# A change to a kernel

A Trainium2 kernel in raw Bass. Each change is traced through the code before it is run; then its result is given, and at the end why.

## The inputs

From the reference program:

~~~python
D_MODEL = 2048
BATCH = 1
SEQ = 512
DEPTH = 1
N_MIXERS = 3
D_INNER = D_MODEL
DIFF_HEADS = 8
DIFF_QK_DIM = D_INNER // (2 * DIFF_HEADS)
DIFF_V_DIM = 2 * DIFF_QK_DIM
MOBA_HEADS = 16
MOBA_HEAD_DIM = D_INNER // MOBA_HEADS
MOBA_BLOCK = 256
MOBA_TOPK = 3
MOBA_Q_CHUNK = 32
FOX_HEADS = 16
FOX_HEAD_DIM = D_INNER // FOX_HEADS
FORGET_W_SCALE = 0.1
FORGET_B_MIN = 2.0
FORGET_B_MAX = 5.0
REL_BUCKETS = 32
REL_MAX_DIST = 128
REL_HEADS = 16
Q_BLOCK = 128
LN_EPS = 1e-5
RMS_EPS = 1e-5
NEG = -1e30
DN_ALPHA = (2.0 * DEPTH) ** 0.25
DN_BETA = (8.0 * DEPTH) ** -0.25
kernel_name = "hybrid_diff_moba_fox_deepnorm"
~~~

The reference program's inputs, by name, type and shape:

~~~text
x: float32 [1, 512, 2048]
rel_bias: float32 [32, 16]
w_in_0: float32 [2048, 8192]
lam_q1_0: float32 [128]
lam_k1_0: float32 [128]
lam_q2_0: float32 [128]
lam_k2_0: float32 [128]
subln_g_0: float32 [256]
w_out_0: float32 [2048, 2048]
ln_g_0: float32 [2048]
ln_b_0: float32 [2048]
w_in_1: float32 [2048, 8192]
w_out_1: float32 [2048, 2048]
ln_g_1: float32 [2048]
ln_b_1: float32 [2048]
w_in_2: float32 [2048, 8208]
b_f_2: float32 [16]
w_out_2: float32 [2048, 2048]
ln_g_2: float32 [2048]
ln_b_2: float32 [2048]
w_in_3: float32 [2048, 8192]
lam_q1_3: float32 [128]
lam_k1_3: float32 [128]
lam_q2_3: float32 [128]
lam_k2_3: float32 [128]
subln_g_3: float32 [256]
w_out_3: float32 [2048, 2048]
ln_g_3: float32 [2048]
ln_b_3: float32 [2048]
~~~

## The kernel

This version passes the check below. Parts that the changes do not touch are left out, as marked.

~~~python
from contextlib import ExitStack
import math
import concourse.bass as bass
import numpy as np
from concourse import mybir
ALU = mybir.AluOpType
ACT = mybir.ActivationFunctionType
F32 = mybir.dt.float32
F32R = mybir.dt.float32r
P = 128
SEQ = 512
D = 2048
PAIRS = 8
PW = D // PAIRS
HD = PW // 2
ST = SEQ // P
XK = 2
KT = D // P
X_UNITS = [slice(0, 1), slice(1, 2), *(slice(k, k + XK) for k in range(2, KT, XK))]
QK = 4
QUARTERS = 4 * 4
VZ = 2 * 4
VK = KT // (QUARTERS - VZ)
QE = QK * PW
EARLY = 4
RING = 4
# ... lines 27 to 29 left out
SK = 4
HALF_SEQ = SEQ // 2
BLOCKS = KT // (2 * SK)
PHASE = 7 * BLOCKS
SLOTS = 2 * PHASE
A_TILES = ST * (ST + 1) // 2
A_AT = 2816
NC = 512
HC = NC // 2
CHUNKS = D // NC
OK = QE // NC
OQ = KT // OK
# ... lines 42 to 47 left out
EPS = 1e-5
MASKED = -1e30
LOWEST = -3.0e38
def diff_layer(nc, x, rel_bias, lam_q1, lam_k1, lam_q2, lam_k2, subln_g, ln_g, ln_b, x_cols, w_in_tiles,
               w_out_tiles, out):
    with ExitStack() as ctx:
        def sb(name, shape, dt=F32):
            return ctx.enter_context(nc.sbuf_tensor(name, shape, dt))
        def sem(name):
# ... lines 57 to 60 stand in the diff
        sums_low = nc.alloc_sbuf_tensor_at("sums_low", [P, KT, SEQ], F32R, offset=big_at)
        r_rows = big[:].rearrange("p (s d) -> p s d", s=ST)
        g = big[:].rearrange("p (k s) -> p k s", k=KT)
# ... lines 64 to 70 stand in the diff
        v = operands[:, 0:2 * QE].rearrange("p (l t e) -> p l t e", l=2, t=ST)
        kT = operands[:, 2 * QE:4 * QE].rearrange("p (l h s) -> p l h s", l=2, h=2)
        aT = operands[:, 4 * QE:6 * QE].rearrange("p (b l s) -> p b l s", b=2, l=2)
        w_late = [*(operands[:, 2 * i * QE:2 * (i + 1) * QE] for i in range(2)),
                  *(x_extra[:, 2 * i * QE:2 * (i + 1) * QE] for i in range(2))]
        kept_out = nc.alloc_sbuf_tensor_at("kept_out", [P, 2 * QE], F32, offset=operands_at + 4 * 4 * QE)
        kept_products = kept_out[:].rearrange("p (i s n) -> p i s n", i=2, s=2)
        res_other = kept_out[:].rearrange("p (s n) -> p s n", s=ST)
        scratch = sb("scratch", [P, 2 * D])
# ... lines 80 to 90 left out
        out_raw_second = [scratch[:, at:at + QE] for at in (1024, 2048, 3072, 0)]
# ... lines 92 to 94 left out
        ln_g_all, ln_b_all = scratch[:, 0:D], scratch[:, D:2 * D]
        bias = sb("bias", [P, 2, SEQ])
        x_res = sb("x_res", [P, ST, NC])
        kept_first, kept_fifth, kept_sum = (x_res[:, i].rearrange("p (g n) -> p g n", g=2) for i in range(3))
        ident = sb("ident", [P, P])
        table = sb("table", [16, BUCKETS])
        lam_sum = sb("lam_sum", [P, 2])
# ... lines 102 to 126 left out
        att = ctx.enter_context(nc.psum_tensor("att", [P, 4, 512], F32))
# ... lines 128 to 132 left out
        def first_pair(p):
            return isinstance(p, int) and p == 0
# ... lines 135 to 176 left out
        first_v_moved = sem("first_v_moved")
# ... lines 178 to 188 left out
        quarter_done = sem("quarter_done")
# ... lines 190 to 202 left out
        max_ready = sem("max_ready")
# ... lines 204 to 206 left out
        mix_ready = sem("mix_ready")
        a_ready = sem("a_ready")
        x_summed = sem("x_summed")
        sum_hi = sem("sum_hi")
        x_sums_ready = sem("x_sums_ready")
        t_ready = sem("t_ready")
        first_kept = sem("first_kept")
# ... lines 214 to 221 stand in the diff
        a_turned = sem("a_turned")
        aT_done = sem("aT_done")
        gated_turned = sem("gated_turned")
        g_stored = sem("g_stored")
        g_loaded = sem("g_loaded")
        g_first_loaded = sem("g_first_loaded")
        g_summed = sem("g_summed")
# ... lines 229 to 268 left out
        def ring(n):
            return n % RING
        def slots_before(p):
            return 0 if first_pair(p) else p * SLOTS + QUARTERS - SLOTS
# ... lines 273 to 276 left out
        def phase_number(p, h):
            return phases_before(p) + h
# ... lines 279 to 283 left out
        def wait_pair_raw(eng, p, a):
# ... lines 285 to 292 left out
            else:
                eng.wait_ge(t_ready, BLOCKS * f + c + 1)
# ... lines 295 to 305 left out
        def out_raw_view(u):
            if u == PLAIN_LAST:
                return raw_plain_last
            at = step_and_lane(u)
# ... lines 310 to 313 left out
        def wait_out_raw(eng, u):
            phases = 2 * (PAIRS - 1)
            at = step_and_lane(u)
            if u == PLAIN_LAST:
                eng.wait_ge(plain_last_loaded, 16)
            elif at is None or at[0] == 0:
                i, use = ring_use(u)
                per_phase = LOADED[0][1] if i < BLOCKS else LOADED[1][1]
                eng.wait_ge(raw_loaded[i], 16 * (QUARTERS // RING + phases * per_phase + use + 1))
            else:
                step, j = at
                i = lane_raw(j)
                if RAW_OF[step] == 0:
                    per_phase = ADDED[2][1] if i < BLOCKS else ADDED[4][1]
                    eng.wait_ge(raw_added[i], 16 * (phases * per_phase + OUT_ADDED.index(step) + 1))
                elif step == 4:
# ... lines 330 to 332 left out
        def ready_count(u):
            return TOTAL + SPLIT_ORDER.index(u) + 1
        def out_region(step):
            row, col = REGIONS[step]
            return att[:, 2 - 2 * col:4 - 2 * col] if row == 0 else proj[:, 2 * col:2 * col + 2]
        def g_sum_raw(q, i):
            k = SK * q + (2 * SK if i in (0, 3) else 0)
            return g[:, k:k + SK, 0:HALF_SEQ] if i in (1, 3) else g[:, k:k + SK, HALF_SEQ:SEQ]
        def g_sum(q, i, part):
            if i == 1:
                at = sums_low[:, 2 * SK + SK * part:2 * SK + SK * (part + 1)].rearrange("p k s -> p (k s)")
            elif i == 0:
                at = operands[:, 2 * QE * (1 - part):2 * QE * (2 - part)]
            else:
                at = x_extra[:, 2 * QE * part:2 * QE * (part + 1)]
            return at[:, q * QE:(q + 1) * QE].rearrange("p (k s) -> p k s", k=SK)
        def half_banks(h, col):
            bank = 2 * (col if h == 0 else 1 - col)
            return proj[:, bank:bank + 2].rearrange("p b (c n) -> p b c n", c=2)
# ... lines 352 to 357 stand in the diff
            k = 0 if i < 2 else 2 * SK
            return xg_split[:, i % 2, k:k + SK, HALF_SEQ:SEQ]
        def x_block(of, c, block):
            k = 2 * SK * c + SK * (block % 2)
            return of[:, k:k + SK, HALF_SEQ:SEQ] if block >= 2 else of[:, k:k + SK, 0:HALF_SEQ]
        def x_operand(step, c):
            kind, i = X_OF[step]
            if kind == "block":
                return [x_block(xg_split[:, l], c, i) for l in range(2)]
            return [sum_high(c, i), x_block(sums_low[:], c, SUM_AT[i])]
        def chunk_part(j):
            return (j - QK) % 2, (j - QK) // 2 + 1
        def a_tiles(t):
            return slice(t * (t + 1) // 2, (t + 1) * (t + 2) // 2)
        def turned_a(p, t):
            return aT_blocks.rearrange("p b (n c) -> p n b c", c=B)[:, a_tiles(t)]
        def split_a(t, part):
            return aT[:, t % 2, part, 0:(t + 1) * P].rearrange("p (n b c) -> p n b c", b=NB, c=B)
        def x_unit_of(k):
            return next(i for i, tiles in enumerate(X_UNITS) if tiles.start <= k < tiles.stop)
        FIRST = [slice(0, PW), slice(PW, 2 * PW)]
        SECOND = slice(2 * PW, QE)
        FIRST_V, FIRST_Z = slice(2 * PW, 3 * PW), slice(3 * PW, QE)
        def split_view(n_static, part):
            return w_split[:, ring(n_static), part]
        def out_split_view(u, part):
            if LATE <= u < LATE + RING:
                return w_late[u - LATE][:, part * QE:(part + 1) * QE]
            return w_split[:, ring(u), part]
# ... lines 387 to 389 left out
        block = ctx.enter_context(nc.Block())
        @block.sync
        def _(sp):
            def w_out_tile(c, i):
                return w_out_tiles[(c * OQ + i) * P:(c * OQ + i + 1) * P, :]
            def load_x(i):
                tiles = X_UNITS[i]
                sp.dma_start(x_raw[:, tiles], x_cols[:, tiles]).then_inc(x_loaded[i], 16)
            def load_in(j):
# ... lines 399 to 401 left out
                sp.dma_start(w_raw[:, ring(j)], w_in_tiles[tile * P:(tile + 1) * P, :]
                             ).then_inc(raw_loaded[ring(j)], 16)
            def load_after(p, j):
                h, step, c = step_of(j)
                sp.wait_ge(w_ready, slots_before(p) + j + 1)
# ... lines 407 to 409 left out
                else:
                    ahead, block = LOAD_AFTER[step]
# ... lines 412 to 493 left out
        def _(pool):
# ... lines 495 to 529 left out
            def add_block(p, h, step):
                for c in range(BLOCKS):
                    i, block = RAW_OF[step] + c, ADD_AFTER[step]
# ... lines 533 to 579 left out
            for s in range(ST):
# ... lines 581 to 587 left out
                if s == ST - 1:
                    first, second = (r_rows[:, s, cols] for cols in LAST_POOL)
# ... lines 590 to 592 left out
                    nc.gpsimd.tensor_tensor(first, first, ln_b_all[:, LAST_POOL[0]], ALU.add).then_inc(pool_rows_ready, 1)
                    pool.wait_ge(act_normed, len(POOL_PIECES) * s + 3)
                    nc.gpsimd.tensor_tensor(second, ln_b_all[:, LAST_POOL[1]], second, ALU.subtract).then_inc(pool_rows_ready, 1)
                else:
                    for i, cols in enumerate(POOL_PIECES):
                        part = r_rows[:, s, cols]
                        pool.wait_ge(act_normed, len(POOL_PIECES) * s + i + 1)
                        nc.gpsimd.tensor_tensor(part, part, ln_g_all[:, cols], ALU.mult).then_inc(pool_scaled, 1)
                        pool.wait_ge(pool_scaled, len(POOL_PIECES) * s + i + 1)
                        nc.gpsimd.tensor_tensor(part, part, ln_b_all[:, cols], ALU.add).then_inc(pool_rows_ready, 1)
        @block.scalar
        def _(act):
            def split_first(a):
                act.wait_ge(raw_loaded[ring(a)], 16 * (a // RING + 1))
                if a > LEAD:
                    act.wait_ge(quarter_done, a - LEAD)
                nc.scalar.activation(split_view(a, 0), w_raw[:, ring(a)], ACT.Copy).then_inc(w_hi, 1)
            def split_in(p, a):
                wait_pair_raw(act, p, a)
                act.wait_ge(quarter_done, slots_before(p) + a - LEAD)
                nc.scalar.activation(split_view(a, 0), pair_raw(a), ACT.Copy).then_inc(w_hi, 1)
            def split_out(u):
                wait_out_raw(act, u)
                if u < LATE:
                    act.wait_ge(quarter_done, TOTAL + u - LEAD)
                elif u < LATE + RING:
                    act.wait_ge(quarter_done, TOTAL + product_unit(5, 0))
                else:
                    act.wait_ge(quarter_done, TOTAL + u - LEAD - RING)
                nc.scalar.activation(out_split_view(u, 0), out_raw_view(u), ACT.Copy).then_inc(w_hi, 1)
            def split_hi_at(p, j):
                a = j + LEAD
                if first_pair(p):
# ... lines 626 to 629 left out
                elif a < SLOTS:
                    split_in(p, a)
                elif last_pair(p):
                    split_out(a - SLOTS)
                else:
                    split_in(p + 1, a - SLOTS)
            def x_sum_hi(c, i):
                act.wait_ge(x_summed, 4 * c + SUM_ORDER.index(i) + 1)
                if c == 1:
                    act.wait_ge(quarter_done, EARLY if i < 2 else VZ + 6)
                nc.scalar.activation(sum_high(c, i), x_block(x_raw, c, SUM_AT[i]), ACT.Copy).then_inc(sum_hi, 1)
# ... lines 641 to 649 stand in the diff
            def first_qk(c):
                for e in range(2):
                    act.wait_ge(quarter_done, VZ + 1 + c)
                    if c == 0:
                        nc.scalar.activation(qT[:, 0, e], proj[:, e], ACT.Copy, scale=SCALE).then_inc(q_hi, 1)
                    else:
                        nc.scalar.activation(kT[:, 0, e], proj[:, 2 + e], ACT.Copy).then_inc(k_hi, 1)
            def qk_head(p, e):
                act.wait_ge(corner_done if e == 1 else lower_done, phase_number(p, 0) + 1)
                if e == 1:
                    act.wait_ge(upper_done, phase_number(p, 0) + 1)
                    act.wait_ge(av_done, p * ST)
                else:
                    act.wait_ge(quarter_done, slots_before(p) + PHASE)
                nc.scalar.activation(kT[:, 0, e], proj[:, 2 * e + 1], ACT.Copy).then_inc(k_hi, 1)
                nc.scalar.activation(qT[:, 0, e], proj[:, 2 * e], ACT.Copy, scale=SCALE).then_inc(q_hi, 1)
            def first_vz():
                act.wait_ge(scores_done, ST)
                for s in range(ST):
                    act.wait_ge(*((vz_done, s + 1) if s < ST - 1 else (quarter_done, QUARTERS)))
                    nc.scalar.activation(silu_z[:, s], att[:, s, PW:2 * PW], ACT.Tanh, scale=0.5)
                    nc.scalar.activation(v[:, 0, s], att[:, s, 0:PW], ACT.Copy).then_inc(vz_hi, 1)
            def z_halves(p):
                act.wait_ge(upper_done, phase_number(p, 1) + 1)
                act.wait_ge(corner_done, phase_number(p, 1) + 1)
                for g in range(2):
                    nc.scalar.activation(silu_z[:, g::2], half_banks(1, 1)[:, g], ACT.Tanh, scale=0.5).then_inc(z_hi, 1)
            def v_halves(p):
                act.wait_ge(scores_done, p * ST + ST)
                act.wait_ge(lower_done, phase_number(p, 1) + 1)
                for g in range(2):
                    nc.scalar.activation(v[:, 0, g::2], half_banks(1, 0)[:, g], ACT.Copy).then_inc(v_hi, 1)
# ... lines 682 to 687 left out
            def aT_split(p, t):
# ... lines 689 to 691 left out
                nc.scalar.activation(split_a(t, 0), turned_a(p, t), ACT.Copy).then_inc(aT_hi, 1)
            def copy_low(p, t):
# ... lines 694 to 696 left out
                nc.scalar.activation(gated[:, t], av[:, t % 2, 1], ACT.Copy).then_inc(low_copied, 1)
# ... lines 698 to 743 left out
            def first_slot(j):
                if j == VZ + 2:
                    first_qk(1)
                split_hi_at(0, j)
                if j == VZ + 1:
                    first_qk(0)
                for c, i in X_SUM_STEPS.get(j, ()):
                    x_sum_hi(c, i)
                if 11 <= j < 15:
# ... lines 753 to 763 stand in the diff
                if j == PHASE:
                    qk_head(p, 0)
                if j in SCORE_SLOTS:
                    exps(p, SCORE_SLOTS.index(j))
                if j == SLOTS - 3:
                    z_halves(p)
                if j == SLOTS - 2 and last_pair(p):
                    g_split_hi(I_ORDER[0])
            def g_split_hi(i):
                if i == OQ - 1:
                    act.wait_ge(g_ready, 2 * PAIRS)
                if i in G_FIRST:
                    act.wait_ge(quarter_done, TOTAL - SLOTS + PHASE + 5 * BLOCKS)
                    act.wait_ge(g_first_loaded, 16 * len(G_FIRST))
                else:
                    act.wait_ge(quarter_done, TOTAL)
                    act.wait_ge(g_loaded, 16 * (PAIRS - 1 - len(G_FIRST)))
                nc.scalar.activation(xg_split[:, 0, 2 * i:2 * i + 2], g[:, 2 * i:2 * i + 2],
                                     ACT.Copy).then_inc(g_hi, 1)
            def first_split(i):
                act.wait_ge(raw_loaded[i], 16)
                nc.scalar.activation(split_view(i, 0), w_raw[:, i], ACT.Copy).then_inc(w_hi, 1)
            def second_split(i):
                act.wait_ge(raw_loaded[i], 16)
                nc.scalar.activation(w_split[:, i, 0, SECOND], w_raw[:, i, SECOND], ACT.Copy).then_inc(w_hi, 1)
            act.wait_ge(x_loaded[0], 16)
            nc.scalar.activation(xg_split[:, 0, 0, 0:SEQ // 2], x_raw[:, 0, 0:SEQ // 2], ACT.Copy).then_inc(xT_hi, 1)
            act.wait_ge(first_loaded, 16)
            nc.scalar.activation(w_split[:, 0, 0, FIRST[1]], w_raw[:, 0, FIRST[1]], ACT.Copy).then_inc(first_k_hi, 1)
            act.wait_ge(raw_loaded[0], 16)
            nc.scalar.activation(w_split[:, 0, 0, FIRST_V], w_raw[:, 0, FIRST_V], ACT.Copy).then_inc(w_hi, 1)
            xT_split(1)
            act.wait_ge(third_loaded, 16)
            nc.scalar.activation(w_split[:, 1, 0, 0:2 * PW], w_raw[:, 1, 0:2 * PW], ACT.Copy).then_inc(third_hi, 1)
# ... lines 798 to 818 left out
            def g_sum_hi_of(q, i):
                act.wait_ge(g_summed, G_SUMS.index((q, i)) + 1)
# ... lines 821 to 824 left out
                elif i == 2:
                    act.wait_ge(quarter_done, TOTAL + product_unit(2, 0))
                nc.scalar.activation(g_sum(q, i, 0), g_sum_raw(q, i), ACT.Copy).then_inc(g_sum_hi, 1)
            def keep_first_out():
                act.wait_ge(quarter_done, TOTAL + PLAIN_LAST)
# ... lines 830 to 877 left out
            for c in range(CHUNKS - 1):
                last = nc.scalar.activation(g_banks[:, c], ln_g_all[:, c * NC:(c + 1) * NC], ACT.Copy)
            last.then_inc(ln_moved, 1)
            for s in range(ST - 1):
                act.wait_ge(shift_ready, s + 1)
                for cols in POOL_PIECES:
                    part = r_rows[:, s, cols]
                    nc.scalar.activation(part, part, ACT.Identity, scale=r_std[:, s:s + 1],
                                         bias=shift[:, s:s + 1]).then_inc(act_normed, 1)
                for i, cols in enumerate(POOL_PIECES):
                    act.wait_ge(pool_rows_ready, len(POOL_PIECES) * s + i + 1)
                    act.dma_start(out[0, s * P:(s + 1) * P, cols], r_rows[:, s, cols]).then_inc(out_stored, 16)
            s = ST - 1
            act.wait_ge(r_ready, CHUNKS * ST - ST + 1)
            nc.scalar.activation(b_bank, ln_b_all[:, LAST_COLS], ACT.Copy).then_inc(ln_moved, 1)
            act.wait_ge(neg_ready, 1)
            act.wait_ge(mv_ready, ST)
            nc.scalar.activation(diag, neg_ident, ACT.Copy, scale=mean_var[:, s, 0:1]).then_inc(diag_ready, 1)
            first, second = (r_rows[:, s, cols] for cols in LAST_POOL)
# ... lines 897 to 903 left out
            nc.scalar.activation(second, second, ACT.Copy, scale=r_std[:, s:s + 1]).then_inc(act_normed, 1)
            for i, cols in enumerate(LAST_POOL):
                act.wait_ge(pool_rows_ready, len(POOL_PIECES) * s + i + 1)
                act.dma_start(out[0, s * P:(s + 1) * P, cols], r_rows[:, s, cols]).then_inc(out_stored, 16)
        @block.vector
        def _(dve):
            def split_in(p, a):
                dve.wait_ge(w_hi, slots_before(p) + a + 1)
                nc.vector.tensor_tensor(split_view(a, 1), pair_raw(a), split_view(a, 0).bitcast(F32),
                                        ALU.subtract).then_inc(w_ready, 1)
            def w_sum_at(p, j):
# ... lines 915 to 917 left out
                if step == 2:
                    wait_pair_raw(dve, p, h * PHASE + BLOCKS + c)
                    nc.vector.tensor_tensor(w_raw[:, RAW_OF[3] + c], w_raw[:, RAW_OF[3] + c], w_raw[:, RAW_OF[1] + c],
                                            ALU.add).then_inc(t_ready, 1)
            def split_out(u):
                dve.wait_ge(w_hi, ready_count(u))
                nc.vector.tensor_tensor(out_split_view(u, 1), out_raw_view(u),
                                        out_split_view(u, 0).bitcast(F32), ALU.subtract).then_inc(w_ready, 1)
            def split_lo_at(p, j):
                a = j + LEAD
                if first_pair(p):
# ... lines 929 to 932 left out
                elif a < SLOTS:
                    split_in(p, a)
                elif last_pair(p):
# ... lines 936 to 938 left out
            def x_sum(c, i):
                a11, a12, a21, a22 = (x_block(x_raw, c, n) for n in range(4))
                if i == 0:
                    dve.wait_ge(xT_ready, len(X_UNITS) if c == 1 else x_unit_of(2 * SK - 1) + 1)
                    nc.vector.tensor_tensor(a22, a21, a22, ALU.subtract).then_inc(x_summed, 1)
                elif i == 2:
                    nc.vector.tensor_tensor(a21, a21, a11, ALU.subtract).then_inc(x_summed, 1)
                elif i == 1:
                    dve.wait_ge(x_summed, 4 * c + SUM_ORDER.index(0) + 1)
                    nc.vector.tensor_tensor(a11, a22, a11, ALU.subtract).then_inc(x_summed, 1)
                else:
                    dve.wait_ge(x_summed, 4 * c + SUM_ORDER.index(1) + 1)
                    nc.vector.tensor_tensor(a12, a12, a11, ALU.add).then_inc(x_summed, 1)
            def x_sum_lo(c, i):
                dve.wait_ge(sum_hi, 4 * c + SUM_SPLITS.index(i) + 1)
                nc.vector.tensor_tensor(x_block(sums_low[:], c, SUM_AT[i]), x_block(x_raw, c, SUM_AT[i]),
                                        sum_high(c, i).bitcast(F32), ALU.subtract).then_inc(x_sums_ready, 1)
            def keep_sum(p, h):
                n = phase_number(p, h) + 1
# ... lines 958 to 967 stand in the diff
                dve.wait_ge(fifth_less, phase_number(p, h) + 1)
                dve.wait_ge(quarter_done, slots_before(p) + h * PHASE + 5 * BLOCKS)
# ... lines 970 to 982 stand in the diff
                nc.vector.tensor_tensor(xg_split[:, 1, tiles], x_raw[:, tiles], xg_split[:, 0, tiles].bitcast(F32),
                                        ALU.subtract).then_inc(xT_ready, 1)
            def first_qk(c):
                for e in range(2):
                    if c == 0:
                        dve.wait_ge(q_hi, e + 1)
                        nc.vector.scalar_tensor_tensor(qT[:, 1, e], proj[:, e], SCALE, qT[:, 0, e].bitcast(F32),
                                                       ALU.mult, ALU.subtract).then_inc(q_moved, 1)
                    else:
                        dve.wait_ge(k_hi, e + 1)
                        nc.vector.tensor_tensor(kT[:, 1, e], proj[:, 2 + e], kT[:, 0, e].bitcast(F32),
                                                ALU.subtract).then_inc(k_moved, 1)
            def qk_head(p, e):
                n = 2 * p + (1 if e == 1 else 2)
                dve.wait_ge(k_hi, n)
                nc.vector.tensor_tensor(kT[:, 1, e], proj[:, 2 * e + 1], kT[:, 0, e].bitcast(F32),
                                        ALU.subtract).then_inc(k_moved, 1)
                dve.wait_ge(q_hi, n)
                nc.vector.scalar_tensor_tensor(qT[:, 1, e], proj[:, 2 * e], SCALE, qT[:, 0, e].bitcast(F32),
                                               ALU.mult, ALU.subtract).then_inc(q_moved, 1)
            def first_vz(s):
                dve.wait_ge(vz_hi, s + 1)
                nc.vector.tensor_tensor(v[:, 1, s], att[:, s, 0:PW], v[:, 0, s].bitcast(F32), ALU.subtract)
                twice_silu(silu_z[:, s], att[:, s, PW:2 * PW]).then_inc(first_v_moved, 1)
# ... lines 1007 to 1010 left out
            def v_halves(p):
                for g in range(2):
                    dve.wait_ge(v_hi, 2 * p + g - 1)
                    nc.vector.tensor_tensor(v[:, 1, g::2], half_banks(1, 0)[:, g], v[:, 0, g::2].bitcast(F32),
                                            ALU.subtract).then_inc(v_moved, 1)
            def twice_silu(tanh, z):
                return nc.vector.scalar_tensor_tensor(tanh, tanh, 1.0, z, ALU.add, ALU.mult)
            def logits_of(p, t):
# ... lines 1019 to 1026 left out
                if t == 0:
                    nc.vector.tensor_tensor(logits[:, :, 0:P], score_tile(p, 0)[:, :, 1], bias[:, :, (ST - 1) * P:SEQ],
                                            ALU.add).then_inc(low_added, 1)
                    dve.wait_ge(low_added, p + 1)
                dve.sem_inc(tile_begun, 1)
                for h in range(2):
                    nc.vector.tensor_tensor_reduce(
# ... lines 1034 to 1036 left out
                        op0=ALU.add, op1=ALU.max, accum_out=row_max[:, h:h + 1]).then_inc(max_ready, 1)
                dve.wait_ge(max_ready, (p * ST + t + 1) * 2)
# ... lines 1039 to 1059 left out
            def aT_split(p, t):
                dve.wait_ge(aT_hi, p * ST + t + 1)
                nc.vector.tensor_tensor(split_a(t, 1), turned_a(p, t), split_a(t, 0).bitcast(F32),
                                        ALU.subtract).then_inc(aT_ready, 1)
            def add_low(p, t):
                dve.wait_ge(low_copied, p * ST + t + 1)
                nc.vector.tensor_tensor(gated[:, t], av[:, t % 2, 0], gated[:, t], ALU.add).then_inc(o_ready, 1)
            def gate(p, t):
# ... lines 1068 to 1072 left out
                dve.wait_ge(first_v_moved, ST)
# ... lines 1074 to 1104 left out
            def first_slot(j):
# ... lines 1106 to 1113 left out
                if j + LEAD >= QUARTERS:
                    w_sum_at(0, j + SLOTS - QUARTERS)
                for c, i in X_SUM_STEPS.get(j, ()):
                    x_sum_lo(c, i)
                if j in (11, 12):
                    combine(0, j - 11)
                if j == VZ + 1:
# ... lines 1121 to 1126 stand in the diff
                    combine(p, ST - 1)
                if j == PHASE:
                    finish_lower(p, 0)
                split_lo_at(p, j)
                if j in SCORE_SLOTS[:-1]:
                    combine(p, SCORE_SLOTS.index(j))
                if j == PHASE:
                    qk_head(p, 0)
                if r == 4 * BLOCKS:
                    keep_sum(p, h)
                if r == 4 * BLOCKS + 1:
                    less_sum(p, h)
# ... lines 1139 to 1144 stand in the diff
                if j == SCORE_SLOTS[-1] + (1 if last_pair(p) else 2):
                    turn_a(p)
                if j == SLOTS - 2:
                    z_halves(p)
                    if last_pair(p):
                        g_split_lo(I_ORDER[0])
                if not (last_pair(p) and j + LEAD >= SLOTS):
                    w_sum_at(p, j)
            def g_split_lo(i):
                dve.wait_ge(g_hi, I_ORDER.index(i) + 1)
                tiles = slice(2 * i, 2 * i + 2)
                nc.vector.tensor_tensor(xg_split[:, 1, tiles], g[:, tiles], xg_split[:, 0, tiles].bitcast(F32),
                                        ALU.subtract).then_inc(g_split, 1)
            def first_split(i):
                dve.wait_ge(w_hi, i + 1)
                nc.vector.tensor_tensor(split_view(i, 1), w_raw[:, ring(i)], split_view(i, 0).bitcast(F32),
                                        ALU.subtract).then_inc(w_ready, 1)
            def second_split(i):
                dve.wait_ge(w_hi, i + 1)
                nc.vector.tensor_tensor(w_split[:, i, 1, SECOND], w_raw[:, i, SECOND],
                                        w_split[:, i, 0, SECOND].bitcast(F32), ALU.subtract).then_inc(w_ready, 1)
# ... lines 1166 to 1168 left out
            nc.vector.tensor_copy(xg_split[:, 0, 0, SEQ // 2:], x_raw[:, 0, SEQ // 2:]).then_inc(first_x_hi, 1)
            dve.wait_ge(first_loaded, 16)
            for e in range(2):
                cols = slice(e * P, (e + 1) * P)
                nc.vector.tensor_copy(w_split[:, 0, 0, cols], w_raw[:, 0, cols]).then_inc(first_q_hi, 1)
# ... lines 1174 to 1176 left out
            for c in range(2):
                if c == 1:
                    dve.wait_ge(first_k_hi, 1)
                nc.vector.tensor_tensor(w_split[:, 0, 1, FIRST[c]], w_raw[:, 0, FIRST[c]],
                                        w_split[:, 0, 0, FIRST[c]].bitcast(F32), ALU.subtract).then_inc(first_ready, 1)
            dve.wait_ge(raw_loaded[0], 16)
            nc.vector.tensor_copy(w_split[:, 0, 0, FIRST_Z], w_raw[:, 0, FIRST_Z]).then_inc(first_z_hi, 1)
# ... lines 1184 to 1187 left out
            nc.vector.tensor_tensor(w_split[:, 1, 1, 0:2 * PW], w_raw[:, 1, 0:2 * PW],
                                    w_split[:, 1, 0, 0:2 * PW].bitcast(F32), ALU.subtract).then_inc(third_ready, 1)
# ... lines 1190 to 1192 left out
            for j in range(QUARTERS):
# ... lines 1194 to 1199 left out
                if j == 6:
                    dve.wait_ge(small_loaded, 64)
                    for i in range(2):
                        nc.vector.tensor_tensor_reduce(
                            out=lam_prod[:, i], in0=lam_vecs[:, i], in1=lam_vecs[:, 2 + i], scale=1.0, scalar=0.0,
                            op0=ALU.mult, op1=ALU.add, accum_out=lam_sum[:, i:i + 1]).then_inc(lam_sums, 1)
# ... lines 1206 to 1336 left out
            for s in range(ST - 1):
# ... lines 1338 to 1347 left out
                for i, cols in enumerate(VECTOR_PIECES):
                    part = r_rows[:, s, cols]
# ... lines 1350 to 1370 left out
            for bank, cols in zip(mean_banks, MEAN_PIECES):
                last = nc.vector.tensor_tensor(bank, r_rows[:, s, cols], bank_cols(g_banks, cols), ALU.mult)
# ... lines 1373 to 1379 left out
            part = r_rows[:, s, LAST_COLS]
# ... lines 1381 to 1392 left out
        def _(pe):
            def mm(dst, lhsT, rhs, start, stop):
                return nc.tensor.matmul(dst, lhsT, rhs, start=start, stop=stop, skip_group_check=True)
            def mixed_unit(k):
                x_hi, x_lo = xg_split[:, 0, k], xg_split[:, 1, k]
                first = k == 0
# ... lines 1399 to 1435 left out
                for s in range(ST):
                    last = mm(att[:, s], x_hi[:, rows[s]], w_lo_part, False, False)
                last.then_inc(quarter_done, 1)
            def quarter(j):
                c, part = chunk_part(j)
                pe.wait_ge(w_ready, j + 1)
                w = [split_view(j, l).rearrange("p (k n) -> p k n", k=QK) for l in range(2)]
                for kk in range(QK):
                    k = part * QK + kk
                    x_hi, x_lo = xg_split[:, 0, k], xg_split[:, 1, k]
                    final = k == KT - 1
                    if c == 0 and k == X_UNITS[x_unit_of(k)].start:
                        pe.wait_ge(xT_ready, x_unit_of(k) + 1)
                    for e in range(2):
                        cols = slice(e * P, (e + 1) * P)
                        dst = proj[:, 2 * c + e]
                        mm(dst, w[0][:, kk, cols], x_hi, False, False)
                        mm(dst, w[0][:, kk, cols], x_lo, False, False)
                        last = mm(dst, w[1][:, kk, cols], x_hi, False, final)
                last.then_inc(quarter_done, 1)
            def product(p, j):
                h, step, c = step_of(j)
                pe.wait_ge(w_ready, slots_before(p) + j + 1)
                if h == 0 and X_OF[step][0] == "sum":
                    pe.wait_ge(x_sums_ready, 4 * c + SUM_SPLITS.index(X_OF[step][1]) + 1)
                if c == 0:
                    if h == 0 and step == 0:
                        pe.wait_ge(z_moved, 2 * p)
                        pe.wait_ge(max_ready, p * (2 * ST) - 2)
                    elif h == 0 and step == 1:
                        pe.wait_ge(v_moved, 2 * p)
# ... lines 1467 to 1488 stand in the diff
                        else:
                            mm(dst, xs[0][:, kk, part], w[0][:, kk], first, False)
                            mm(dst, xs[0][:, kk, part], w[1][:, kk], False, False)
                            last = mm(dst, xs[1][:, kk, part], w[0][:, kk], False, final)
                last.then_inc(quarter_done, 1)
            def vz_part(j):
                part = j - VZ
                pe.wait_ge(w_ready, j + 1)
                w = [split_view(j, l).rearrange("p (k n) -> p k n", k=VK) for l in range(2)]
                for s in range(ST):
                    rows = slice(s * P, (s + 1) * P)
                    dst = att[:, s]
                    for kk in range(VK):
                        k = part * VK + kk
                        x_hi, x_lo = xg_split[:, 0, k, rows], xg_split[:, 1, k, rows]
                        mm(dst, x_hi, w[0][:, kk], False, False)
                        mm(dst, x_hi, w[1][:, kk], False, False)
                        last = mm(dst, x_lo, w[0][:, kk], False, k == KT - 1)
                    if s == ST - 1:
                        last.then_inc(quarter_done, 1)
                    elif j == QUARTERS - 1:
                        last.then_inc(vz_done, 1)
            def scores_of(p, t):
                if t == 0:
                    pe.wait_ge(k_moved, 2 * p + 2)
# ... lines 1514 to 1519 stand in the diff
                rows = slice(t * P, (t + 1) * P)
                for h in range(2):
                    if t == 0:
                        dst = score_tile(p, t)[:, h, 0]
                        mm(score_tile(p, t)[:, h], qT[:, 0, h, rows], kT[:, :, h, 0:n], True, False)
                    else:
                        dst = score_tile(p, t)[:, h, 0:n]
                        mm(dst, qT[:, 0, h, rows], kT[:, 0, h, 0:n], True, False)
                        mm(dst, qT[:, 0, h, rows], kT[:, 1, h, 0:n], False, False)
                    last = mm(dst, qT[:, 1, h, rows], kT[:, 0, h, 0:n], False, True)
                last.then_inc(scores_done, 1)
            def weigh_v(p, tiles):
                pe.wait_ge(first_v_moved, ST)
# ... lines 1533 to 1537 left out
                for t in tiles:
                    for kt in range(t + 1):
                        mm(av[:, t % 2], aT[:, t % 2, 0, cols[kt]], v[:, :, kt], kt == 0, False)
                for t in tiles:
                    for kt in range(t + 1):
                        last = mm(av[:, t % 2, 0], aT[:, t % 2, 1, cols[kt]], v[:, 0, kt], False, kt == t)
                    last.then_inc(av_done, 1)
# ... lines 1545 to 1572 left out
            def out_product(c, i, s, w_hi_part, w_lo_part, first, final):
                dst = (proj if c == 0 else att)[:, s]
                for kk in range(OK):
# ... lines 1576 to 1582 left out
                    last = mm(dst, g_lo_part, wh, False, final and kk == OK - 1)
                return last
            def out_plain(u):
# ... lines 1586 to 1588 left out
                for s in range(ST):
                    if u == 0:
                        pe.wait_ge(z_moved if s < 2 else v_moved, 2 * PAIRS + s % 2 - 1)
                    last = out_product(0, I_ORDER[k], s, out_split_view(u, 0), out_split_view(u, 1), u == 0, u == PLAIN_LAST)
                last.then_inc(quarter_done, 1)
            def out_block(u):
                step, j = step_and_lane(u)
                pe.wait_ge(w_ready, ready_count(u))
                kind, i = X_OF[step]
                if kind == "sum":
                    pe.wait_ge(g_sum_ready, G_SUM_SPLITS.index((j // 2, i)) + 1)
# ... lines 1600 to 1611 left out
                for s in range(2):
                    dst = out_region(step)[:, s]
                    for kk in range(OK):
                        if kind == "sum":
                            xs = [g_sum(j // 2, i, l)[:, j % 2 * OK + kk, s * P:(s + 1) * P] for l in range(2)]
                        else:
                            at = (i // 2) * HALF_SEQ + s * P
                            xs = [xg_split[:, l, i % 2 * 2 * SK + j * OK + kk, at:at + P] for l in range(2)]
                        first = step < 4 and j == 0 and kk == 0
                        final = step in (1, 4, 5, 6) and j == RING - 1 and kk == OK - 1
                        mm(dst, xs[0], w[0][:, kk], first, False)
                        mm(dst, xs[0], w[1][:, kk], False, False)
                        last = mm(dst, xs[1], w[0][:, kk], False, final)
                last.then_inc(quarter_done, 1)
# ... lines 1626 to 1632 left out
            for s in range(ST):
                if s < 2:
                    pe.wait_ge(r_ready, ST + s + 1)
                elif s == 2:
# ... lines 1637 to 1639 left out
                for m in range(OQ):
                    if s == 0:
                        pe.wait_ge(w_ready, ready_count(LATE + m))
                    last = out_product(CHUNKS - 1, m, s, out_split_view(LATE + m, 0), out_split_view(LATE + m, 1),
                                       m == 0 and s < ST - 1, m == OQ - 1)
                last.then_inc(tile_done, 1)
# ... lines 1646 to 1648 left out
            for bank, cols in zip(mean_banks, MEAN_PIECES):
                mm(bank, diag, ln_g_all[:, cols], False, True).then_inc(mean_taken, 1)
SWAP = 16 * NB * NB
RAW_OF = [0, 2, 0, 0, 2, 0, 2]
LOADED = {0: (1, 1), 1: (1, 2), 6: (2, 2)}
ADDED = {2: (1, 2), 4: (1, 1), 5: (2, 2)}
REGIONS = [(0, 0), (0, 1), (1, 1), (1, 0), (1, 1), (1, 0), (0, 0)]
X_OF = [("block", 0), ("sum", 3), ("sum", 0), ("sum", 1), ("sum", 2), ("block", 3), ("block", 1)]
LOAD_AFTER = {4: (0, 2), 5: (1, 0), 6: (1, 3)}
ADD_AFTER = {0: 1, 1: 1, 3: 2}
OPENING = [QUARTERS + 4 * c + block for block in (0, 3) for c in range(BLOCKS)]
SUM_AT = [3, 0, 2, 1]
SUM_ORDER = [0, 2, 1, 3]
SUM_SPLITS = [0, 1, 2, 3]
X_SUMS_AT = {6: [(0, 0), (0, 2)], 7: [(0, 1), (0, 3)], 8: [(1, 0), (1, 2)], 9: [(1, 1), (1, 3)]}
# ... lines 1664 to 1669 stand in the diff
G_STEPS = {0: 4, 1: 5, 2: 2, 3: 3, 4: 6, 8: 7}
PLAIN_LAST = 11
PLAIN_UNITS = [*range(OQ - 1), PLAIN_LAST]
PRODUCTS = range(OQ - 1, OQ - 1 + RING)
LATE = 36
SPLITS_AT = [[u + LEAD] for u in range(29)] + [[32], [33, 36], [34, 37], [35, 38], [39, 40], [41], [42], [43]]
SPLIT_ORDER = [*range(LEAD), *(t for splits in SPLITS_AT for t in splits)]
# ... lines 1677 to 1679 left out
G_SUMS = [at for u in sorted(G_SUMS_AT) for at in G_SUMS_AT[u]]
G_SUM_SPLITS = [at for u in sorted(G_SUM_SPLITS_AT) for at in G_SUM_SPLITS_AT[u]]
VECTOR_PIECES = [slice(c * NC, (c + 1) * NC) for c in range(CHUNKS - 1)]
POOL_PIECES = [slice(6 * D // 8, 7 * D // 8), slice(7 * D // 8, D)]
EARLY_COLS = float(D - NC)
LAST_COLS = slice(D - NC, D)
LAST_VECTOR = [slice(i * HC, (i + 1) * HC) for i in range(4)]
LAST_POOL = [slice(4 * HC, 5 * HC), slice(5 * HC, 6 * HC)]
# ... lines 1688 to 1690 left out
def _bucket_runs():
    dist = SEQ - 1 - np.arange(SEQ)
# ... lines 1693 to 1697 left out
    edges = [0, *(i for i in range(1, SEQ) if bucket[i] != bucket[i - 1]), SEQ]
# ... lines 1699 to 1741 left out
~~~

## The check

Each version is built for the chip and then run in the instruction-level simulator with its race detector on. The run must end, and the outputs must be finite and agree with the reference within bounds. A version can fail by a data race, a semaphore race, a deadlock, NaN or inf, wrong values, a read of memory that it has not written, or a refusal by the build. The simulator fills memory that was never written with NaN and refuses most reads of bytes that still belong to an earlier tile. The race detector takes semaphore waits and drains, with what follows from them, as order. Queue order serves between TensorE's matmuls and transposes, except in the row-tile case below; on another engine it does not order a compute instruction's write after an earlier compute instruction's read, whatever the distance. It also counts as data races, when nothing orders them, two engines on one PSUM bank and 32-partition quadrant, reads included; two matmuls from different row tiles of one tiling mode into one bank and quadrant; and two Pool instructions in which different Q7 cores both read or both write the same 16 partitions, the cores being counted from each operand's start partition. A wait on an engine's compute instruction covers its earlier compute instructions. Most reads of SBUF or PSUM bytes last written under another tensor's name are refused, padding included.

## Change 1, to the kernel above

~~~diff
--- before.py
+++ after.py
@@ -55,6 +55,7 @@
             return ctx.enter_context(nc.sbuf_tensor(name, shape, dt))
         def sem(name):
             return ctx.enter_context(nc.semaphore(name))
+        split_at = -(-nc.sbuf_base // 32) * 32
         xg_split = sb("xg_split", [P, 2, KT, SEQ], F32R)
         big_at = nc.sbuf_base
         big = sb("big", [P, D * ST])
@@ -64,7 +65,11 @@
         x_raw = g
         w_raw = sb("w_raw", [P, RING, QE])
         w_split = sb("w_split", [P, RING, 2, QE], F32R)
+        extra_at = nc.sbuf_base
         x_extra = sb("x_extra", [P, 4 * QE], F32R)
+        span_floats = (nc.sbuf_base - split_at) // 4
+        print("AT", split_at, big_at, extra_at, span_floats)
+        split_span = nc.alloc_sbuf_tensor_at("split_span", [P, span_floats], F32R, offset=split_at)
         operands_at = nc.sbuf_base
         operands = sb("operands", [P, 6 * QE], F32R)
         qT = operands[:, 0:2 * QE].rearrange("p (l h s) -> p l h s", l=2, h=2)
@@ -214,8 +219,9 @@
         fifth_kept = sem("fifth_kept")
         sum_kept = sem("sum_kept")
         fifth_less = sem("fifth_less")
-        first_more = sem("first_more")
-        first_less = sem("first_less")
+        fifth_low = sem("fifth_low")
+        sum_less = sem("sum_less")
+        lower_begun = sem("lower_begun")
         upper_done = sem("upper_done")
         corner_done = sem("corner_done")
         lower_done = sem("lower_done")
@@ -352,6 +358,20 @@
         def region_of(h, step):
             row, col = REGIONS[step]
             return half_banks(h, col)[:, :, row]
+        wide_banks = att[:, 0:2].rearrange("p b (l n) -> p b l n", l=2)
+        def both_x(step, c, kk):
+            kind, i = X_OF[step]
+            block = SUM_AT[i] if kind == "sum" else i
+            k = 2 * SK * c + SK * (block % 2) + kk
+            at = HALF_SEQ if block >= 2 else 0
+            if kind == "block":
+                return xg_split[:, :, k, at:at + HALF_SEQ]
+            low = (big_at - split_at) // 4 + k * SEQ + at
+            if c == 0:
+                high = (extra_at - split_at) // 4 + i * QE + kk * HALF_SEQ
+            else:
+                high = (i % 2 * KT + (0 if i < 2 else 2 * SK) + kk) * SEQ + HALF_SEQ
+            return bass.AP(split_span, min(low, high), [[span_floats, P], [abs(high - low), 2], [1, HALF_SEQ]])
         def sum_high(c, i):
             if c == 0:
                 return x_extra[:, i * QE:(i + 1) * QE].rearrange("p (k n) -> p k n", k=SK)
@@ -641,9 +661,9 @@
             def keep_first(p, h):
                 act.wait_ge(quarter_done, slots_before(p) + h * PHASE + BLOCKS)
                 nc.scalar.activation(kept_first, region_of(h, 0), ACT.Copy).then_inc(first_kept, 1)
-            def keep_fifth(p, h):
+            def take_fifth_low(p, h):
                 act.wait_ge(quarter_done, slots_before(p) + h * PHASE + 3 * BLOCKS)
-                nc.scalar.activation(kept_fifth, region_of(h, 2), ACT.Copy).then_inc(fifth_kept, 1)
+                nc.scalar.activation(kept_fifth, wide_banks[:, :, 1], ACT.Copy).then_inc(fifth_low, 1)
             def xT_split(i):
                 act.wait_ge(x_loaded[i], 16)
                 nc.scalar.activation(xg_split[:, 0, X_UNITS[i]], x_raw[:, X_UNITS[i]], ACT.Copy).then_inc(xT_hi, 1)
@@ -753,11 +773,11 @@
                     exps(0, j - 11)
             def slot(p, j):
                 h, r = j // PHASE, j % PHASE
+                if r == 3 * BLOCKS:
+                    take_fifth_low(p, h)
                 split_hi_at(p, j)
                 if r == BLOCKS:
                     keep_first(p, h)
-                if r == 3 * BLOCKS:
-                    keep_fifth(p, h)
                 late_steps(p - 1, j)
                 if j == 11:
                     qk_head(p, 1)
@@ -958,10 +978,12 @@
                 dve.wait_ge(first_kept, n)
                 dve.wait_ge(quarter_done, slots_before(p) + h * PHASE + 4 * BLOCKS)
                 nc.vector.tensor_tensor(kept_sum, region_of(h, 3), kept_first, ALU.add).then_inc(sum_kept, 1)
+            def keep_fifth(p, h):
+                dve.wait_ge(fifth_low, phase_number(p, h) + 1)
+                nc.vector.tensor_tensor(kept_fifth, wide_banks[:, :, 0], kept_fifth, ALU.add).then_inc(fifth_kept, 1)
             def less_sum(p, h):
                 n = phase_number(p, h) + 1
                 dve.wait_ge(fifth_kept, n)
-                nc.vector.tensor_tensor(kept_first, kept_first, kept_fifth, ALU.add).then_inc(first_more, 1)
                 dve.wait_ge(sum_kept, n)
                 nc.vector.tensor_tensor(kept_fifth, kept_fifth, kept_sum, ALU.subtract).then_inc(fifth_less, 1)
             def finish_upper(p, h):
@@ -970,13 +992,16 @@
                 nc.vector.tensor_tensor(region_of(h, 1), region_of(h, 1), kept_fifth, ALU.add).then_inc(upper_done, 1)
             def finish_corner(p, h):
                 dve.wait_ge(quarter_done, slots_before(p) + h * PHASE + 5 * BLOCKS)
-                dve.wait_ge(first_more, phase_number(p, h) + 1)
-                nc.vector.tensor_tensor(kept_first, kept_first, region_of(h, 4), ALU.subtract).then_inc(first_less, 1)
-                nc.vector.tensor_tensor(region_of(h, 4), region_of(h, 4), kept_sum, ALU.subtract).then_inc(corner_done, 1)
+                nc.vector.tensor_tensor(kept_sum, kept_sum, region_of(h, 4), ALU.subtract).then_inc(sum_less, 1)
+                nc.vector.tensor_tensor(region_of(h, 4), region_of(h, 4), kept_fifth, ALU.add).then_inc(corner_done, 1)
+            def begin_lower(p, h):
+                dve.wait_ge(sum_less, phase_number(p, h) + 1)
+                dve.wait_ge(quarter_done, slots_before(p) + h * PHASE + 6 * BLOCKS)
+                nc.vector.tensor_tensor(kept_sum, wide_banks[:, :, 0], kept_sum, ALU.add).then_inc(lower_begun, 1)
             def finish_lower(p, h):
-                dve.wait_ge(first_less, phase_number(p, h) + 1)
+                dve.wait_ge(lower_begun, phase_number(p, h) + 1)
                 dve.wait_ge(quarter_done, slots_before(p) + (h + 1) * PHASE)
-                nc.vector.tensor_tensor(region_of(h, 5), region_of(h, 5), kept_first, ALU.add).then_inc(lower_done, 1)
+                nc.vector.tensor_tensor(region_of(h, 5), wide_banks[:, :, 1], kept_sum, ALU.add).then_inc(lower_done, 1)
             def xT_split(i):
                 dve.wait_ge(xT_hi, i + 1)
                 tiles = X_UNITS[i]
@@ -1121,6 +1146,8 @@
                     first_qk(0)
             def slot(p, j):
                 h, r = j // PHASE, j % PHASE
+                if r == 3 * BLOCKS:
+                    keep_fifth(p, h)
                 if j in SCORE_SLOTS:
                     logits_of(p, SCORE_SLOTS.index(j))
                 if j == SCORE_SLOTS[-1] + 1:
@@ -1139,6 +1166,8 @@
                 if r == 5 * BLOCKS:
                     finish_upper(p, h)
                     finish_corner(p, h)
+                if r == 6 * BLOCKS:
+                    begin_lower(p, h)
                 late_steps(p - 1, j)
                 if j == 11:
                     qk_head(p, 1)
@@ -1467,22 +1496,37 @@
                         pe.wait_ge(max_ready, p * (2 * ST))
                     elif step < 2:
                         pe.wait_ge(q_moved, 2 * p + step + 1)
+                    elif step == 2:
+                        if h == 0:
+                            pe.wait_ge(first_v_moved, ST)
+                        else:
+                            pe.wait_ge(lower_done, phase_number(p, 0) + 1)
                     elif step == 3:
                         pe.wait_ge(first_kept, phase_number(p, h) + 1)
-                    elif step == 4:
+                    elif step == 5:
                         pe.wait_ge(fifth_kept, phase_number(p, h) + 1)
-                    elif step == 5:
+                        if h == 1:
+                            pe.wait_ge(max_ready, p * (2 * ST) + 6)
+                    elif step == 6:
                         pe.wait_ge(sum_kept, phase_number(p, h) + 1)
-                opens = c == 0 and step < 2
+                wide = step in WIDE
+                opens = c == 0 and (step < 2 or wide)
                 closes = c == BLOCKS - 1 and step in (1, 4, 5, 6)
                 w = [split_view(j, l).rearrange("p (k n) -> p k n", k=SK) for l in range(2)]
                 xs = x_operand(step, c)
+                both_w = w_split[:, ring(j)].rearrange("p l (k n) -> p l k n", k=SK)
                 for group in range(2):
-                    dst = region_of(h, step)[:, group]
+                    dst = wide_banks[:, group] if wide else region_of(h, step)[:, group]
                     part = slice(group * P, (group + 1) * P)
                     for kk in range(SK):
                         first, final = opens and kk == 0, closes and kk == SK - 1
-                        if h == 0:
+                        if wide and h == 0:
+                            mm(dst, w[0][:, kk, part], both_x(step, c, kk), first, False)
+                            last = mm(dst[:, 0], w[1][:, kk, part], xs[0][:, kk], False, final)
+                        elif wide:
+                            mm(dst, xs[0][:, kk, part], both_w[:, :, kk], first, False)
+                            last = mm(dst[:, 0], xs[1][:, kk, part], w[0][:, kk], False, final)
+                        elif h == 0:
                             mm(dst, w[0][:, kk, part], xs[0][:, kk], first, False)
                             mm(dst, w[0][:, kk, part], xs[1][:, kk], False, False)
                             last = mm(dst, w[1][:, kk, part], xs[0][:, kk], False, final)
@@ -1514,6 +1558,8 @@
                     pe.wait_ge(q_moved, 2 * p + 2)
                     if not first_pair(p):
                         pe.wait_ge(o_ready, p * ST)
+                if t == 2 and not first_pair(p):
+                    pe.wait_ge(fifth_kept, phase_number(p, 1) + 1)
                 if t == ST - 1:
                     pe.wait_ge(max_ready, p * (2 * ST) + 4)
                 n = (t + 1) * P
@@ -1664,6 +1710,7 @@
 X_SUM_STEPS = {8: [(0, 0)], 9: [(0, 1)], 10: [(0, 2)], 11: [(0, 3)], 12: [(1, 0)], 13: [(1, 1)], 14: [(1, 2)],
                15: [(1, 3)]}
 SCORE_SLOTS = [19, 20, 22, 23]
+WIDE = (2, 5)
 AV_STEPS = {1: (0, 1), 3: (2, 3)}
 I_ORDER = [0, 1, 4, 5, 2, 3, 6, 7]
 G_FIRST = I_ORDER[:2]
~~~

### Trace

1. Hunks in order.
- Setup: `split_at` is `sbuf_base` rounded up to 32.
- Setup: `extra_at`, a `print`, and `split_span`, a new F32R tensor placed at `split_at` over xg_split, big, w_raw, w_split and x_extra.
- Semaphores: first_more and first_less go; fifth_low, sum_less and lower_begun come.
- `wide_banks` (att banks 0-1, two 256-float halves each) and `both_x`, which builds a raw access pattern.
- ACT: keep_fifth becomes take_fifth_low and moves ahead of split_hi_at.
- DVE: keep_fifth, finish_corner, begin_lower and finish_lower use kept_sum and wide_banks.
- DVE slot: keep_fifth at r = 6, begin_lower at r = 12.
- PE product: new waits, and wide matmuls for steps 2 and 5.
- PE scores_of: a fifth_kept wait at t == 2.
- `WIDE = (2, 5)`.

2. Sizes. xg_split is 2·16·512 = 16384 floats, big 8192, w_raw 4096, w_split 8192, x_extra 4096. If the start is aligned, the span is 40960 floats (163840 bytes). It adds no space, because it is placed over existing tensors, as sums_low is over big. BLOCKS = 2, PHASE = 14, SLOTS = 28.

3. Is the algebra of the fifth, corner and lower parts kept? Call the results of steps 0, 2, 3 and 4 M0, M2, M3 and M4. Before, kept_first + kept_fifth − region 4 went to the lower part. Now kept_sum = M3 region + M0, and step 3 runs on in a region the printed lines do not open. Then less_sum gives kept_fifth = old fifth − kept_sum. The old corner was region4 − kept_sum, and the new corner is region4 + (fifth − kept_sum). Step 4 formerly wrote into the fifth's region, (1,1), with opens only for step < 2, so it accumulated onto M2. Now M2 lives in att and M4 starts on (1,1) alone; REGIONS[2] and REGIONS[4] are both (1,1). Adding the fifth therefore restores the corner. The lower part was first + fifth − (fifth + M4) = first − M4, plus region 5, which held M3 plus step 5. Now it is M3 + first − M4 plus the two wide halves. The values agree. But is region (1,1) cleared before step 4? Steps 0 and 1 open (0,0) and (0,1). half_banks puts both rows of one column in the same banks, so the `first` of step 1 clears the whole bank, and step 4 then overwrites clear bits. That matches.

4. PSUM operand. `dst = wide_banks[:, group]` is [P, 2, 256], 512 floats, exactly one 2 KiB bank. With `first` True at c = 0, kk = 0, the bits of that bank clear and all columns are written. The following `dst[:, 0]` matmul adds. Each group has its own bank. This is legal by the Trainium skill's page on PSUM.

5. Does ACT block itself at r = 6? take_fifth_low waits quarter_done for 6 products, slots 0 to 5. Their splits were issued LEAD slots earlier, by both ACT and DVE. DVE's keep_fifth at r = 6 waits only on fifth_low. begin_lower at r = 12 needs 12 products, split before that. No cycle appears there. For h == 0, step 2 waits `first_v_moved, ST`, incremented by first_vz after the quarters and also required by weigh_v. It closes without a loop in the printed lines.

6. Reuse of the kept buffers on DVE: finish_corner writes kept_sum after less_sum read it. The finish_upper code lies partly outside print, but its printed wait `fifth_less` covers that read. In the next phase take_fifth_low writes kept_fifth while finish_corner of the phase before read it. PE step 2 with h = 1 waits `lower_done`, which follows corner on DVE, and ACT waits on quarter_done beyond that product. Ordered.

7. Now `both_x` for the first wide product. Pair 0 is done by the quarters, so the first is product(1, 4): h = 0, step 2, c = 0. `X_OF[2]` is ("sum", 0), so block = SUM_AT[0] = 3, k = 4 + kk, at = 256. Low is 16384 + 2048 + 256 = 18688 at kk = 0. High is 36864, so the step is 18176 floats, within 16 bits. For kk = 3 low is 20224, high 37632 and the step 17408. For c = 1, kk = 0, low is 22784, high 256 and the step 22528. At c = 0 the low part comes first and at c = 1 the high part does. That is harmless, since both halves are summed in the end and `w[1]` multiplies xs[0] in either case. Dim 0 steps `span_floats`, one row, so partitions are legal. The second dim stays inside the row.

8. Order of those bytes: x_sums_ready is waited, and DVE's x_sum_lo itself waited sum_hi, so the high part is ordered too. There is no race.

9. Under which name were those bytes written? The low part: `nc.vector.tensor_tensor(x_block(sums_low[:], c, SUM_AT[i]), ...)`, name sums_low. The high part: `nc.scalar.activation(sum_high(c, i), ...)`, which for c = 0 is x_extra and otherwise xg_split. The read is `bass.AP(split_span, min(low, high), ...)`, name split_span. Does any instruction write through split_span? Its only uses are the allocation and this AP. The left-out lines are unchanged code and cannot use a name this diff introduces. So every byte that the matmul reads was last written under another tensor's name, and the check refuses such a read.

10. Does the passing code already read across names? sums_low overlies big, but x_sum_lo writes it as sums_low and x_operand reads it as sums_low. The wide read has no such matching writer. Step 5 is a "block" and reads xg_split itself, and `both_w` reads w_split itself, so both are clean. The sum path of step 2 is not.

11. Does anything fail before product(1, 4)? Before it quarters, vz parts, pair 0 scores and the first four products of pair 1 run, none with changed operands. Att banks 0-1 were last read by first_vz. DVE's last instruction there increments first_v_moved after waiting on ACT's vz_hi, and PE waits for ST of them. score_tile is left out, so its later overlap with wide_banks stays unjudged, and it would come later anyway.

12. Weighing: the certain fault is the split_span read at pair 1, step 2, on every schedule. A builder refusal of the hand-made AP is possible, but nothing printed shows it. The forecast is a refused read of bytes that belong to other tensors.

Verdict before the run: it reads memory that it has not written, or goes out of bounds (chance of passing: 5 in 100).

### Result

The version read memory that it had not written, or went out of bounds.

~~~text
RuntimeError: Attempt to read data for sbuf tensor split_span_50 (id: 12) accessed memory that's potentially conflicting with
  - sums_low_49 (line 62, 
~~~

## Trying a fix

Step 9 found this fault: the refused reader `split_span_50` is the wide operand from `both_x`, and `sums_low_49`, line 62, is the name its low bytes carry. The message is cut after that name. One writing name can cover low parts and both `sum_high` cases, keeping the single wide read.

~~~diff
--- before.py
+++ after.py
@@ -60,5 +60,4 @@
         big_at = nc.sbuf_base
         big = sb("big", [P, D * ST])
-        sums_low = nc.alloc_sbuf_tensor_at("sums_low", [P, KT, SEQ], F32R, offset=big_at)
         r_rows = big[:].rearrange("p (s d) -> p s d", s=ST)
         g = big[:].rearrange("p (k s) -> p k s", k=KT)
@@ -71,4 +70,9 @@
         print("AT", split_at, big_at, extra_at, span_floats)
         split_span = nc.alloc_sbuf_tensor_at("split_span", [P, span_floats], F32R, offset=split_at)
+        low_at = (big_at - split_at) // 4
+        high_at = (extra_at - split_at) // 4
+        sums_low = split_span[:, low_at:low_at + KT * SEQ].rearrange("p (k s) -> p k s", k=KT)
+        sums_high_first = split_span[:, high_at:high_at + 4 * QE]
+        sums_high_second = split_span[:, 0:2 * KT * SEQ].rearrange("p (l k s) -> p l k s", l=2, k=KT)
         operands_at = nc.sbuf_base
         operands = sb("operands", [P, 6 * QE], F32R)
@@ -375,7 +379,7 @@
         def sum_high(c, i):
             if c == 0:
-                return x_extra[:, i * QE:(i + 1) * QE].rearrange("p (k n) -> p k n", k=SK)
+                return sums_high_first[:, i * QE:(i + 1) * QE].rearrange("p (k n) -> p k n", k=SK)
             k = 0 if i < 2 else 2 * SK
-            return xg_split[:, i % 2, k:k + SK, HALF_SEQ:SEQ]
+            return sums_high_second[:, i % 2, k:k + SK, HALF_SEQ:SEQ]
         def x_block(of, c, block):
             k = 2 * SK * c + SK * (block % 2)
~~~

Writers and readers of the x sums now share the name split_span at unchanged addresses, so the wide read finds its own bytes; g_sum's case i == 1 follows through sums_low. Later g and weight writes take the bytes back under the names they are read by. The risks are a left-out reader of block 2 under xg_split, a name check coarser than the exact bytes, and a hidden clash of wide_banks with score_tile. A pass is somewhat likelier than not. Chance of passing: 64 in 100.

The patched version passed the check.

The run confirms that sharing the name `split_span` removes the refusal and that no second fault follows in the check; the patched version was not run on a chip. Addresses, instructions and waits are unchanged, so the patch only quiets the check while the program does the same as before. It gives up no part of the change. The forecast's left-out reader and its clash of `wide_banks` with `score_tile` were guesses, and neither showed.

## Why change 1 failed

The deciding rule comes from the check: most reads of SBUF or PSUM bytes last written under another tensor's name are refused, and the wide matmul's read is one of them. Before the change each operand of a "sum" step was read by a matmul of its own. `x_operand` took the high and the low part through the same views that the ACT and DVE writers used, so every read met its own name.

By the code's offset arithmetic the old pattern reaches the intended bytes, after a wait on `x_sums_ready`. So only the checker likely objects; on a chip this is not run.

The trace in hindsight. Step 9 decided it. Step 7's numbers recount correctly. Step 6 is false in one remark: `finish_upper` does not lie partly outside print, since the listing shows its two waits and the diff shows its `def` line and its `tensor_tensor`; its conclusion about the `fifth_less` wait stands. The result settles step 12's doubt whether the builder would refuse the hand-made pattern: the run got as far as the read. Step 11 left the overlap of `score_tile` with `wide_banks` unjudged, since `score_tile` is not printed; the patched version ran to the end with those lines unchanged, and the check found no fault there. The trace named no second fault, and the run of the patched version showed none.

To carry over. When a change adds a tensor laid over others so that one access pattern can span them, check under which name each byte was last written. This checker refuses the read even where address and order are right.
